# A change to a kernel

A Trainium2 kernel in Tile. Each change is traced through the code before it is run; then its result is given, and at the end why.

## The inputs

From the reference program:

~~~python
D_MODEL = 2048
BATCH = 1
SEQ = 256
DEPTH = 1
N_MEM = 256
HG_HEADS = 16
HG_KDIM = 128
HG_VDIM = 128
D_HG = HG_HEADS * HG_KDIM
D_HG_V = HG_HEADS * HG_VDIM
M2_HEADS = 32
M2_HEADDIM = 64
D_M2 = M2_HEADS * M2_HEADDIM
M2_GROUPS = 8
M2_DSTATE = 128
M2_CONV = 4
D_XBC = D_M2 + 2 * M2_GROUPS * M2_DSTATE
CHUNK = 64
XA_HEADS = 4
XA_HEADDIM = D_MODEL // XA_HEADS
D_FF = 5632
FFN_CONV = 3
NORM_EPS = 1e-6
M2_NORM_EPS = 1e-5
LB_FLOOR = 1e-30
IN_SPLITS = (D_HG, D_HG, D_HG_V, D_HG_V, D_M2, D_XBC, M2_HEADS, D_MODEL, D_MODEL)
N_IN = D_HG + D_HG + D_HG_V + D_HG_V + D_M2 + D_XBC + M2_HEADS + D_MODEL + D_MODEL
kernel_name = "hybrid_hgrn2_mamba2_gated_xattn_convglu"
_drawn_inputs = setup_inputs
def setup_inputs(seed: int = 0) -> dict:
    key = jax.random.key(seed)
    ks = jax.random.split(key, 32)
    L = DEPTH
    f32 = jnp.float32
    def nrm(k, shape, scale):
        return jax.random.normal(k, shape, f32) * scale
    dt0 = jnp.exp(jax.random.uniform(ks[8], (L, M2_HEADS), f32) * (math.log(0.1) - math.log(0.001))
                  + math.log(0.001))
    return {
        "x": nrm(ks[0], (BATCH, SEQ, D_MODEL), 1.0),
        "mem": nrm(ks[1], (BATCH, N_MEM, D_MODEL), 1.0),
        "mix_norm_g": 1.0 + nrm(ks[2], (L, D_MODEL), 0.02),
        "w_in": nrm(ks[3], (L, D_MODEL, N_IN), D_MODEL ** -0.5),
        "hg_lb_logits": 1.0 + nrm(ks[4], (L, D_HG), 0.3),
        "hg_norm_g": 1.0 + nrm(ks[5], (L, D_HG_V), 0.02),
        "m2_conv_w": nrm(ks[6], (L, M2_CONV, D_XBC), M2_CONV ** -0.5),
        "m2_conv_b": nrm(ks[7], (L, D_XBC), 0.02),
        "m2_dt_bias": dt0 + jnp.log(-jnp.expm1(-dt0)),
        "m2_A_log": jnp.log(jax.random.uniform(ks[9], (L, M2_HEADS), f32, 1.0, 16.0)),
        "m2_D": 1.0 + nrm(ks[10], (L, M2_HEADS), 0.1),
        "m2_norm_g": 1.0 + nrm(ks[11], (L, D_M2), 0.02),
        "w_branch_hg": nrm(ks[12], (L, D_HG_V, D_MODEL), D_HG_V ** -0.5),
        "w_branch_m2": nrm(ks[13], (L, D_M2, D_MODEL), D_M2 ** -0.5),
        "w_out": nrm(ks[14], (L, D_MODEL, D_MODEL), D_MODEL ** -0.5),
        "mem_norm_g": 1.0 + nrm(ks[15], (D_MODEL,), 0.02),
        "xa_norm_g": 1.0 + nrm(ks[16], (L, D_MODEL), 0.02),
        "xa_wq": nrm(ks[17], (L, D_MODEL, D_MODEL), D_MODEL ** -0.5),
        "xa_wkv": nrm(ks[18], (L, D_MODEL, 2 * D_MODEL), D_MODEL ** -0.5),
        "xa_wo": nrm(ks[19], (L, D_MODEL, D_MODEL), D_MODEL ** -0.5),
        "ffn_norm_g": 1.0 + nrm(ks[20], (L, D_MODEL), 0.02),
        "ffn_w_up": nrm(ks[21], (L, D_MODEL, 2 * D_FF), D_MODEL ** -0.5),
        "ffn_conv_w": nrm(ks[22], (L, FFN_CONV, D_FF), FFN_CONV ** -0.5),
        "ffn_conv_b": nrm(ks[23], (L, D_FF), 0.02),
        "ffn_w_down": nrm(ks[24], (L, D_FF, D_MODEL), D_FF ** -0.5),
        "final_norm_g": 1.0 + nrm(ks[25], (D_MODEL,), 0.02),
    }
def setup_inputs(seed=0):
    import zlib
    import numpy as np
    out = dict(_drawn_inputs(seed))
    spreads = {}
    factors = {'hg_norm_g': 5.746,
     'm2_conv_b': 4.096,
     'm2_norm_g': 6.069,
     'mem_norm_g': 8.0,
     'xa_norm_g': 8.0,
     'ffn_norm_g': 4.325,
     'ffn_conv_b': 6.233,
     'final_norm_g': 2.725}
    for name, (base, spread) in spreads.items():
        noise = np.random.default_rng([zlib.crc32(name.encode()), seed]).standard_normal(out[name].shape)
        drawn = base * np.exp(spread * noise) if base else spread * noise
        out[name] = __import__('jax').numpy.asarray(drawn.astype(out[name].dtype))
    for name, factor in factors.items():
        out[name] = (out[name] * factor).astype(out[name].dtype)
    return out
~~~

## The kernel

This version passes the check below. Parts that the changes do not touch are left out, as marked.

~~~python
from contextlib import ExitStack
import numpy as np
import concourse.bass as bass
import concourse.tile as tile
from concourse import mybir
from concourse._compat import with_exitstack
F32 = mybir.dt.float32
F32R = mybir.dt.float32r
I32 = mybir.dt.int32
U8 = mybir.dt.uint8
AF = mybir.ActivationFunctionType
ALU = mybir.AluOpType
AX = mybir.AxisListType
PSUM = bass.MemoryType.PSUM
DRAM = bass.MemoryType.DRAM
P = 128
T = 256
D = 2048
KD = D // P
FF = 5632
KF = FF // P
HEADS = 16
GROUPS = 8
EPS = 1e-6
M2_EPS = 1e-5
LN2 = 0.6931471805599453
LEVELS = (1, 2, 4, 8, 16, 32, 64)
PCOLS = {}
# ... lines 29 to 34 left out
NPAR = _off
SMALL = 5
B = 32
NS = 6
NST = 7
def down_steps(half):
    rest = list(range(NST, KF // 2))
    if half:
        rest = rest[-4:] + rest[:-4]
    steps = []
    for s, ordinary in enumerate((3, 2, 1, 2, 1, 1, 1) if half else (2, 2, 2, 2, 2, 2, 1)):
        steps += [(False, rest.pop(0)) for _ in range(ordinary)] + [(True, s)]
    return steps + [(False, k) for k in rest]
MASKW = SMALL * B
CONSTW = P + T + P + B
@with_exitstack
def hybrid_trunk(ctx, tc, xT, memT, par, cst, msk, w_k0, w_ka, w_va, w_hg, w_hv, w_hog, w_ghg, w_bhg, w_dt,
                 w_z, w_m2, w_gm2, w_bm2, w_out, w_q, w_o, w_up, w_dn, fin_g, outT):
    nc = tc.nc
    V, S, G, PE = nc.vector, nc.scalar, nc.gpsimd, nc.tensor
    cp = ctx.enter_context(tc.tile_pool(name="cp", bufs=1))
    dp = ctx.enter_context(tc.tile_pool(name="dp", bufs=1, space=DRAM))
    big = ctx.enter_context(tc.tile_pool(name="big", bufs=1))
    wp = ctx.enter_context(tc.tile_pool(name="wp", bufs=3))
    pj = ctx.enter_context(tc.tile_pool(name="pj", bufs=4, space=PSUM))
    pl = ctx.enter_context(tc.tile_pool(name="pl", bufs=2, space=PSUM))
    pm_ = ctx.enter_context(tc.tile_pool(name="pmisc", bufs=2, space=PSUM))
    pin = []
    def mm(*args, **kwargs):
        ins = PE.matmul(*args, **kwargs)
        if pin:
            tc.keep_in_program_order(ins)
    order = [w_ka[n] for n in range(KD - NS)]
    order += [w_hv[0, i] for i in range(4)] + [w_hog[0, i] for i in range(4)]
    for h in range(1, HEADS, 2):
        order += [w_hg[h - 1 + i // 2, i % 2] for i in range(4)]
        q = h // 4 + 1
        tok = w_ghg[h % 4 // 2] if q == HEADS // 4 else w_hog[q] if h % 4 == 1 else w_hv[q]
        order += [tok[i] for i in range(4)]
    order += [w_dt[0]] + [w_z[0, i] for i in range(4)] + [w_m2[0, i] for i in range(4)]
    for c in range(4):
        order += [w_ghg[c, i] for i in range(4) if c >= 2] + [w_bhg[c, i] for i in range(4)]
    for g in range(1, GROUPS):
        order += [w_z[g // 2, i] for i in range(4) if g % 2 == 0] + [w_m2[g, i] for i in range(4)]
    NF = 2
    order += [w_gm2[c, i] for c in range(NF) for i in range(4)]
    for c in range(4):
        order += [w_bm2[c, i] for i in range(4)]
        if c + NF < 4:
            order += [w_gm2[c + NF, i] for i in range(4)]
    order += [w_out[n] for n in range(KD)]
    order += [w_q[n] for n in range(KD)]
# ... lines 87 to 92 left out
    AHEAD = 2
    WB = 5
    ready = []
    state = {"issued": 0, "used": 0}
    def halves(w, c, d, table=None):
        raw, cols, parts = w
        half = (cols // 256) * 128
        a, b = (0, half) if c < half else (half, cols)
        if c == a:
            hi = wp.tile([P, 1024], F32R, name="hi", bufs=WB)
            lo = wp.tile([P, 1024], F32R, name="lo", bufs=WB)
            parts.append((a, b, hi, lo))
        _, _, hi, lo = parts[-1]
        if table:
            with tc.tile_critical():
                nc.scalar.preload_act_table_set(table)
                S.copy(out=hi[:, c - a:d - a], in_=raw[:, c:d])
        else:
            S.copy(out=hi[:, c - a:d - a], in_=raw[:, c:d])
        V.tensor_tensor(out=lo[:, c - a:d - a], in0=raw[:, c:d],
                        in1=hi[:, c - a:d - a].bitcast(F32), op=ALU.subtract)
    def fetch(pool=wp, name="raw", bufs=3):
        src = order[state["issued"]]
        state["issued"] += 1
        w = (pool.tile([P, 2048], F32, name=name, bufs=bufs), src.shape[1], [])
        return src, w
    def issue():
# ... lines 120 to 123 left out
        if seven:
            ready.append(seven_forms(w[0]))
            return
        half = (cols // 256) * 128
        last = state["issued"] == len(order) - KF // 2 + 2
        halves(w, 0, half, "natural_log_exp_and_others" if last else None)
        halves(w, half, cols)
        ready.append(w[2])
    def seven_forms(raw):
        b11, b22, b12, b21 = [raw[:, 512 * i:512 * (i + 1)] for i in range(4)]
        forms = []
        def both(c, d):
            hi = wp.tile([P, 1024], F32R, name="hi", bufs=WB)
            lo = wp.tile([P, 1024], F32R, name="lo", bufs=WB)
            S.copy(out=hi[:, 0:d - c], in_=raw[:, c:d])
            V.tensor_tensor(out=lo[:, 0:d - c], in0=raw[:, c:d], in1=hi[:, 0:d - c].bitcast(F32),
                            op=ALU.subtract)
            forms.extend((hi[:, i:i + 512], lo[:, i:i + 512]) for i in range(0, d - c, 512))
# ... lines 142 to 151 left out
    def step():
        pin.append(True)
        for gen in list(background):
            if next(gen, False) is False:
                background.remove(gen)
        pin.pop()
    def drain():
        while background:
            step()
    def pause(n):
        for _ in range(n):
            yield True
    def prefetch(ahead):
        while state["issued"] < min(state["used"] + ahead, len(order)):
            issue()
    def weights():
        step()
        prefetch(1 + AHEAD)
        state["used"] += 1
        parts = ready.pop(0)
        return parts if state["used"] - 1 in sums else viewer(parts)
    def viewer(parts):
        def view(j, width):
            for a, b, hi, lo in parts:
                if a <= j * width < b:
                    o = j * width - a
                    return hi[:, o:o + width], lo[:, o:o + width]
        return view
# ... lines 180 to 192 left out
    def mm_run(ps, w, items, first, last, low_first=False):
        hl_run(ps, [(*w(j, P), hl) for j, hl in items], first, last, low_first)
    def project(hl):
        w = weights()
        ps = pj.tile([P, 512], F32, name="proj")
        mm_run(ps, w, [(k, hl[:, k, :]) for k in range(KD)], True, True, state["used"] % 2 == 0)
        return ps
    def project_tok(hl):
        ps = [pj.tile([P, 512], F32, name="proj") for _ in range(2)]
        for i in range(4):
            w = weights()
            for j in range(4):
                k = 4 * i + j
                wh, wl = w(j, 512)
                for g in range(2):
                    x1 = hl[:, k, g * P:(g + 1) * P]
                    x2 = hl[:, k, T + g * P:T + (g + 1) * P]
                    mm(ps[g], lhsT=x1, rhs=wh, start=(k == 0), stop=False)
                    mm(ps[g], lhsT=x1, rhs=wl, start=False, stop=False)
                    mm(ps[g], lhsT=x2, rhs=wh, start=False, stop=(k == KD - 1))
        return ps
    def join(pool, ps, out):
        tmp = pool.tile([P, T], F32, name="jt", bufs=2)
        S.copy(out=tmp, in_=ps[:, T:2 * T])
        V.tensor_tensor(out=out, in0=ps[:, 0:T], in1=tmp, op=ALU.add)
    def join_add(pool, ps, res, out):
        tmp = pool.tile([P, T], F32, name="jt", bufs=2)
        V.tensor_tensor(out=out, in0=ps[:, 0:T], in1=res, op=ALU.add)
        S.copy(out=tmp, in_=ps[:, T:2 * T])
        V.tensor_tensor(out=out, in0=out, in1=tmp, op=ALU.add)
    def split_scaled(dst, src, g):
        S.activation(out=dst[:, 0:T], in_=src, func=AF.Copy, scale=g)
        V.scalar_tensor_tensor(out=dst[:, T:2 * T], in0=src, scalar=g, in1=dst[:, 0:T].bitcast(F32),
                               op0=ALU.mult, op1=ALU.subtract)
    def split(dst, src):
        S.copy(out=dst[..., 0:T], in_=src)
        V.tensor_tensor(out=dst[..., T:2 * T], in0=src, in1=dst[..., 0:T].bitcast(F32), op=ALU.subtract)
    def rsqrt(out, ps, scale, eps_t):
        S.activation(out=out, in_=ps, func=AF.Ln, bias=eps_t, scale=scale)
        S.activation(out=out, in_=out, func=AF.Exp, scale=-0.5)
    def sumsq(pool, acc, src, first):
        if first:
            S.activation(out=acc, in_=src, func=AF.Square)
        else:
            sq = pool.tile([P, T], F32, name="sq", bufs=2)
            S.activation(out=sq, in_=src, func=AF.Square)
            V.tensor_tensor(out=acc, in0=acc, in1=sq, op=ALU.add)
    def row_rsqrt(pool, out, acc):
        ps = pm_.tile([P, 512], F32, name="misc")
        mm(ps[:, 0:T], lhsT=ones, rhs=acc, start=True, stop=True)
        rsqrt(out, ps[:, 0:T], 1.0 / D, eps_t)
    def col_rsqrt(out, acc):
        ps = pm_.tile([P, 512], F32, name="misc")
        for g in range(2):
            mm(ps[:, g:g + 1], lhsT=acc[:, g * P:(g + 1) * P], rhs=ones[:, 0:1],
                      start=True, stop=True)
        rsqrt(out, ps[:, 0:2], 1.0 / D, eps_t)
    s1 = big.tile([P, KD, 512], F32R, name="s1")
    s2 = big.tile([P, KD, 512], F32R, name="s2")
    par_t = cp.tile([P, NPAR], F32, name="par_t")
    cst_t = cp.tile([P, CONSTW], F32, name="cst_t")
    msk_t = cp.tile([P, MASKW], U8, name="msk_t")
    ones = cp.tile([P, P], F32, name="ones")
    eps_t = cp.tile([P, 1], F32, name="eps_t")
    eps2_t = cp.tile([P, 1], F32, name="eps2_t")
# ... lines 258 to 260 left out
    def pc(name, i=0, n=1):
        o, _ = PCOLS[name]
        return par_t[:, o + i:o + i + n]
# ... lines 264 to 267 left out
    kT_d = dp.tile([P, KD, T], F32, name="kT_d")
    h2_d = dp.tile([KD, P, T], F32, name="h2_d")
    rows_d = dp.tile([T, D], F32, name="rows_d")
    cum_d = dp.tile([32, T], F32, name="cum_d")
    r_mc = cp.tile([P, 2], F32, name="r_mc")
    with tc.tile_pool(name="st", bufs=1) as st:
        mraw = st.tile([P, KD, T], F32, name="mraw")
        xraw = big.tile([P, KD, T], F32, name="h")
        mski = st.tile([P, MASKW], I32, name="mski")
        macc = st.tile([P, T], F32, name="macc")
        xacc = st.tile([P, T], F32, name="xacc")
        r_mb = st.tile([P, T], F32, name="r_mb")
        r_xb = st.tile([P, T], F32, name="r_xb")
        nc.scalar.dma_start(out=par_t[:, 0:7 * KD], in_=par[:, 0:7 * KD])
        nc.scalar.preload_act_table_set("natural_log_exp_and_others")
        wps = pm_.tile([P, 512], F32, name="misc")
        for _ in range(8):
            mm(wps[:, 0:P], lhsT=ones, rhs=ones, start=True, stop=True)
        pss = [pj.tile([P, 512], F32, name="proj") for _ in range(4)] \
            + [pl.tile([P, 512], F32, name="lev") for _ in range(NS - 4)]
        W = NS * P
        def first_block(k, raw):
            split_scaled(s1[:, k, :], mraw[:, k, :], pc("mem_g", k))
            hi = wp.tile([P, 1024], F32R, name="hi", bufs=WB)
            lo = wp.tile([P, 1024], F32R, name="lo", bufs=WB)
            for c, d in ((0, W // 2), (W // 2, W)) if k < 2 else ((0, W),):
                S.copy(out=hi[:, c:d], in_=raw[:, c:d])
                V.tensor_tensor(out=lo[:, c:d], in0=raw[:, c:d], in1=hi[:, c:d].bitcast(F32),
                                op=ALU.subtract)
            sumsq(st, macc, mraw[:, k, :], k == 0)
            return hi, lo
        def column(n, k):
            c = slice(n * P, (n + 1) * P)
            return parts[k][0][:, c], parts[k][1][:, c], s1[:, k, :]
        parts = {}
        for kk in range(KD // 2):
            raw = st.tile([P, 2 * W], F32, name="raw0", bufs=4)
            if kk == 0:
                for k in range(2):
                    nc.sync.dma_start(out=mraw[:, k, :], in_=memT[:, k, :])
                    nc.sync.dma_start(out=raw[:, k * W:(k + 1) * W],
                                      in_=w_k0[kk, :, k * W:(k + 1) * W])
            else:
                nc.sync.dma_start(out=mraw[:, 2 * kk:2 * kk + 2, :], in_=memT[:, 2 * kk:2 * kk + 2, :])
                nc.sync.dma_start(out=raw, in_=w_k0[kk])
# ... lines 313 to 324 left out
        for n in range(KD):
            ps = pss[n] if n < len(pss) else project(s1)
            if n == 0:
                row_rsqrt(st, r_mb, macc)
# ... lines 329 to 341 left out
            if n >= 10:
                for k in range((n - 10) * KD // 6, (n - 9) * KD // 6):
                    u = st.tile([P, T], F32, name="u", bufs=2)
# ... lines 345 to 347 left out
            kt = st.tile([P, T], F32, name="kt", bufs=2)
# ... lines 349 to 352 left out
        lb = st.tile([P, 4, KD], F32, name="lb")
        V.tensor_tensor(out=lb[:, 0], in0=pc("lb", 0, KD), in1=pc("lb", 0, KD), op=ALU.subtract)
        S.activation(out=lb[:, 0], in_=lb[:, 0], func=AF.Exp)
        V.reciprocal(out=lb[:, 1], in_=lb[:, 0])
        V.tensor_tensor(out=lb[:, 0], in0=lb[:, 0], in1=lb[:, 1], op=ALU.mult)
        V.tensor_tensor(out=lb[:, 1], in0=lb[:, 0], in1=lb[:, 0], op=ALU.subtract)
        qsc = cp.tile([P, KD], F32, name="qsc")
# ... lines 360 to 363 left out
        S.activation(out=lb[:, 3], in_=lb[:, 2], func=AF.Ln)
        lnl = cp.tile([P, KD], F32, name="lnl")
        nlnl = cp.tile([P, KD], F32, name="nlnl")
        V.tensor_scalar(out=lnl, in0=lb[:, 3], scalar1=-60.0 * LN2, scalar2=None, op0=ALU.add)
        V.tensor_scalar(out=nlnl, in0=lnl, scalar1=-1.0, scalar2=None, op0=ALU.mult)
    pm = big.tile([P, 2, D], F32, name="h")
    mx = ctx.enter_context(ExitStack())
    mp = mx.enter_context(tc.tile_pool(name="mp", bufs=1))
    ab = [mp.tile([P, 3 * P], F32, name=f"a{i}") for i in range(2)]
    for a in ab:
        G.memset(a, 0.0)
    def softplus_neg_abs(x, w, absolute=False):
        if not absolute:
            S.activation(out=w, in_=x, func=AF.Abs)
            x = w
        S.activation(out=w, in_=x, func=AF.Exp, scale=-1.0)
        S.activation(out=w, in_=w, func=AF.Ln, bias=1.0)
    def free(t, off, dims):
        return bass.AP(t.tensor, t.offset + off, [list(t.ap[0])] + [list(d) for d in dims])
    def hg_values():
        ps = project_tok(s2)
        v = mp.tile([P, 2, 512], F32, name="vc", bufs=2)
        for g in range(2):
            S.copy(out=v[:, g, :], in_=ps[g])
        return v
    def hg_gates():
        ps = project_tok(s2)
        w = mp.tile([P, 2, 512], F32, name="sz", bufs=2)
        sg = mp.tile([P, 2, 512], F32, name="sg", bufs=2)
        for g in range(2):
            S.activation(out=w[:, g, :], in_=ps[g], func=AF.Abs)
            S.activation(out=sg[:, g, :], in_=ps[g], func=AF.Relu, scale=-1.0)
        softplus_neg_abs(w, w, absolute=True)
        V.tensor_tensor(out=sg, in0=sg, in1=w, op=ALU.add)
        S.activation(out=sg, in_=sg, func=AF.Exp, scale=-1.0)
        return sg
    def hg_project(h):
        ps = project(s2)
        kq = mp.tile([P, 2, T], F32, name="kq", bufs=2)
        tmp = mp.tile([P, T], F32, name="jt", bufs=2)
        S.activation(out=tmp, in_=ps[:, T:2 * T], func=AF.Copy, scale=qsc[:, h:h + 1])
        V.scalar_tensor_tensor(out=kq[:, 1, :], in0=ps[:, 0:T], scalar=qsc[:, h:h + 1], in1=tmp,
                               op0=ALU.mult, op1=ALU.add)
        ps = project(s2)
        zz = mp.tile([P, 1, T], F32, name="sz", bufs=2)
        join(mp, ps, zz[:, 0, :])
        return kq, zz
    def turned(y, n, name):
        yq = mp.tile([P, 64 * n], F32, name="yq", bufs=1)
        V.transpose(out=yq, in_=y)
        yd = dp.tile([n * B, T], F32, name=name, bufs=4)
        for b in range(P // B):
            G.dma_start(out=yd.rearrange("(n i) (b f) -> b i n f", i=B, b=P // B)[b],
                        in_=yq[b * B:(b + 1) * B, :].rearrange("i (n f) -> i n f", n=n))
        return yd
    def split_turned(dst, yc, g):
        y = mp.tile([P, T], F32, name="jt", bufs=2)
        S.activation(out=y.rearrange("p (g b t) -> p g b t", b=P // B, g=2),
                     in_=yc.rearrange("p (b g t) -> p g b t", b=P // B, g=2), func=AF.Copy, scale=g)
        split(dst, y)
    def hg_scan(h, kq, zz, v, sg):
        hv = slice((h % 4) * P, (h % 4 + 1) * P)
        yield from pause(2 * (h % 2))
        w = mp.tile([P, 2, T], F32, name="w", bufs=1)
        S.activation(out=w[:, 0, :], in_=zz[:, 0, :], func=AF.Abs)
        S.activation(out=w[:, 1, :], in_=zz[:, 0, :], func=AF.Abs, bias=nlnl[:, h:h + 1])
        softplus_neg_abs(w, w, absolute=True)
        lf = mp.tile([P, T], F32, name="lf", bufs=1)
# ... lines 432 to 435 left out
        bb = mp.tile([P, 2, T], F32, name="bb", bufs=1)
        V.tensor_tensor_scan(out=bb[:, 1, :], data0=smask, data1=lf, initial=0.0,
                             op0=ALU.mult, op1=ALU.add)
        S.mul(out=bb[:, 0, :], in_=bb[:, 1, :], mul=-1.0)
        t = mp.tile([P, T], F32, name="t", bufs=1)
        V.scalar_tensor_tensor(out=t, in0=zz[:, 0, :], scalar=0.0, in1=w[:, 0, :],
                               op0=ALU.max, op1=ALU.add)
        S.activation(out=kq[:, 0, :], in_=t, func=AF.Exp, scale=-1.0)
        ql = mp.tile([P, T // B, B + B // 2], F32, name="ql", bufs=1)
        q1 = ql[:, :, B:B + B // 2]
        S.copy(out=ql[:, :, 0:B], in_=kq[:, 1, :].rearrange("p (b t) -> p b t", t=B))
        S.activation(out=q1, in_=free(lf, 1, [(B, T // B), (2, B // 2)]), func=AF.Exp)
        e = [mp.tile([P, 3, T], F32, name=f"e{j}", bufs=1) for j in range(2)]
        lev = {hw: e[i // 3][:, i % 3, :] for i, hw in enumerate(LEVELS[1:])}
        for j in range(2):
            for hw in LEVELS[1 + 3 * j:4 + 3 * j]:
                nb = T // (2 * hw)
                V.tensor_tensor(out=lev[hw].rearrange("p (n c i) -> p n c i", c=2, i=hw),
                                in0=free(bb, 0, [(2 * hw, nb), (T + hw, 2), (1, hw)]),
                                in1=free(bb, hw - 1, [(2 * hw, nb), (T, 2), (0, hw)]),
                                op=ALU.subtract)
            S.activation(out=e[j], in_=e[j], func=AF.Exp)
        ec = mp.tile([P, T], F32, name="ec", bufs=1)
        S.activation(out=ec[:, 0:P], in_=bb[:, 0, 0:P], func=AF.Exp, bias=bb[:, 1, P - 1:P])
        S.activation(out=ec[:, P:T], in_=bb[:, 1, P:T], func=AF.Exp)
        yield True
        V.tensor_tensor(out=q1, in0=q1, in1=free(kq, T + 1, [(B, T // B), (2, B // 2)]), op=ALU.mult)
        for hw in LEVELS[1:]:
# ... lines 464 to 468 left out
        V.tensor_tensor(out=ecv, in0=ecv, in1=free(kq, 0, [(T + P, 2), (1, P)]), op=ALU.mult)
        yield from pause(2)
        a = ab[h % 2]
        lp = pl.tile([P, 512], F32, name="lev")
        ep = pl.tile([P, 512], F32, name="lev")
# ... lines 474 to 498 left out
        S.copy(out=a[:, P:2 * P], in_=ep[:, 0:P])
        sm = mp.tile([P, 2, B], F32, name="sm", bufs=1)
# ... lines 501 to 512 left out
        for g in range(2):
            V.tensor_copy(out=a[0:2 * B, 2 * g * P + 2 * B:2 * g * P + 4 * B],
                          in_=lp[g * 2 * B:(g + 1) * 2 * B, o64:o64 + 2 * B])
        for blk in range(P // B):
            rows = slice(blk * B, (blk + 1) * B)
            V.tensor_copy(out=free(a[rows, :], blk * B, [(2 * P, 2), (1, B)]), in_=sm[rows])
        gap = 4 if h + 1 < HEADS else 2
        yield from pause(gap)
        ps = pm_.tile([P, 512], F32, name="misc")
        mm(ps[:, 0:P], lhsT=a[:, 0:P], rhs=v[:, 0, hv], start=True, stop=True)
        mm(ps[:, P:T], lhsT=a[:, P:T], rhs=v[:, 0, hv], start=True, stop=False)
        mm(ps[:, P:T], lhsT=a[:, T:3 * P], rhs=v[:, 1, hv], start=False, stop=True)
        y = mp.tile([P, T], F32, name="y", bufs=1)
        yv = y.rearrange("p (b g c) -> p g b c", g=2, c=B)
        pv = ps[:, 0:T].rearrange("p (g b c) -> p g b c", g=2, c=B)
        V.tensor_tensor(out=yv, in0=pv, in1=sg[:, :, hv].rearrange("p g (b c) -> p g b c", c=B),
                        op=ALU.mult)
        r = mp.tile([P, 4], F32, name="rt", bufs=2)
        for g in range(2):
            S.activation(out=pv[:, g], in_=yv[:, g], func=AF.Square, accum_out=r[:, g:g + 1])
        rsqrt(r[:, 2:4], r[:, 0:2], 1.0 / P, eps_t)
        for g in range(2):
            S.activation(out=yv[:, g], in_=yv[:, g], func=AF.Copy, scale=r[:, 2 + g:3 + g])
        yd = turned(y, P // B, "y_d")
        yc = mp.tile([P, T], F32, name="yc", bufs=2)
        G.dma_start(out=yc, in_=yd)
        yield from pause(gap)
        split_turned(yh[:, h, :], yc, pc("hg_g", h))
    yh = big.tile([P, KD, 512], F32R, name="s1")
    vs, sgs = [hg_values()], [hg_gates()]
    for h in range(HEADS):
        background.append(hg_scan(h, *hg_project(h), vs[h // 4], sgs[h // 4]))
        if h % 2 and h // 4 + 1 == HEADS // 4:
            c = h % 4 // 2
            for g, ps in enumerate(project_tok(s2)):
                S.copy(out=pm[:, g, c * 512:(c + 1) * 512], in_=ps)
        elif h % 4 == 1:
            sgs.append(hg_gates())
        elif h % 4 == 3:
            vs.append(hg_values())
    dt_tok = cp.tile([P, 2, 32, 2], F32, name="dt_tok")
    cum_tok = cp.tile([P, 2, 32], F32, name="cum_tok")
    def m2_dt():
        ps = project(s2)
        rows = mp.tile([P, 2, T], F32, name="bb", bufs=1)
        raw, cum = rows[:, 0, :], rows[:, 1, :]
# ... lines 559 to 561 left out
        w = mp.tile([P, T], F32, name="lf", bufs=1)
        softplus_neg_abs(raw[0:32], w[0:32])
        V.scalar_tensor_tensor(out=raw[0:32], in0=raw[0:32], scalar=0.0, in1=w[0:32],
                               op0=ALU.max, op1=ALU.add)
        an = mp.tile([P, 1], F32, name="an", bufs=1)
        S.activation(out=an[0:32], in_=pc("alog")[0:32], func=AF.Exp)
        V.tensor_scalar(out=w[0:32], in0=raw[0:32], scalar1=an[0:32], scalar2=-1.0,
                        op0=ALU.mult, op1=ALU.mult)
        one = mp.tile([P, T], F32, name="r", bufs=1)
        V.memset(one[0:32], 1.0)
        V.tensor_tensor_scan(out=cum[0:32], data0=one[0:32], data1=w[0:32], initial=0.0,
                             op0=ALU.mult, op1=ALU.add)
        nc.sync.dma_start(out=cum_d, in_=cum[0:32])
        background.append(m2_dt_rows(raw, cum))
    def m2_dt_rows(raw, cum):
        yield from pause(2)
        ps = pm_.tile([P, 512], F32, name="misc")
        for g in range(2):
            for o, x in ((0, raw), (64, cum)):
                ins = PE.transpose(ps[:, o + 32 * g:o + 32 * g + 32], x[0:32, g * P:(g + 1) * P],
                                   eye[0:32, 0:32])
                tc.keep_in_program_order(ins)
        V.tensor_copy(out=dt_tok, in_=free(ps, 0, [(32, 2), (1, 32), (0, 2)]))
        V.tensor_copy(out=cum_tok, in_=ps[:, 64:128].rearrange("p (g h) -> p g h", g=2))
    def m2_chunk(g, i):
        return 2 * g + i if i < 2 else (16 + g if i == 2 else 24 + g)
    def m2_gates():
        zt = mp.tile([P, 2, 512], F32, name="sg", bufs=2)
        for q, ps in enumerate(project_tok(s2)):
            S.copy(out=zt[:, q, :], in_=ps)
        return zt
    def m2_project(g):
        sz = mp.tile([P, 4, T], F32, name="sz", bufs=2)
        cb = mp.tile([P, 4, T], F32, name="vc", bufs=2)
        nc.sync.dma_start(out=cb, in_=cum_d[4 * g:4 * g + 4, :].partition_broadcast(P))
        for i in range(4):
            c = m2_chunk(g, i)
            ps = project(s2)
            raw = mp.tile([P, T], F32, name="t", bufs=1)
            join(mp, ps, raw)
            o = sz[:, i, :]
            S.activation(out=o, in_=raw, func=AF.Identity, bias=pc("m2_cb", c),
                         scale=pc("m2_cw", 4 * c + 3))
            for s in range(1, 4):
                V.scalar_tensor_tensor(out=o[:, s:T], in0=raw[:, 0:T - s],
                                       scalar=pc("m2_cw", 4 * c + 3 - s), in1=o[:, s:T],
                                       op0=ALU.mult, op1=ALU.add)
        return sz, cb
    def m2_scan(g, sz, cb, zt):
        yield from pause(0 if g in (0, GROUPS - 1) else 1 + 2 * (g % 2))
        xc = mp.tile([P, 2 * T], F32, name="w", bufs=1)
        xv = xc.rearrange("p (m i t) -> p i m t", i=2, t=B)
        S.activation(out=xv, in_=sz[:, 0:2, :].rearrange("p i (m t) -> p i m t", t=B), func=AF.Silu)
        S.activation(out=sz[:, 2:4, :], in_=sz[:, 2:4, :], func=AF.Silu)
        if g % 2 == 0:
            S.activation(out=zt, in_=zt, func=AF.Silu)
        yd = turned(xc, T // B, "x_d")
        x = mp.tile([P, 2, T], F32, name="kq", bufs=2)
        G.dma_start(out=x, in_=yd.rearrange("(q p) c -> p q c", p=P))
        lm = [mp.tile([P, 2, 3 * P], F32, name=f"e{j}", bufs=1) for j in range(2)]
        for j in range(4):
            hd = 4 * g + j
            l = lm[j // 2][:, j % 2, :]
            S.activation(out=l[:, 0:T], in_=cb[:, j, :], func=AF.Relu, scale=-1.0,
                         bias=cum_tok[:, 0, hd:hd + 1])
            S.activation(out=l[:, T:3 * P], in_=cb[:, j, P:T], func=AF.Relu, scale=-1.0,
                         bias=cum_tok[:, 1, hd:hd + 1])
        for j in range(2):
            S.activation(out=lm[j], in_=lm[j], func=AF.Exp, scale=-1.0)
        yield from pause(2)
        bm, cm = sz[:, 2, :], sz[:, 3, :]
        ps = pm_.tile([P, 512], F32, name="misc")
        mm(ps[:, 0:T], lhsT=bm[:, 0:P], rhs=cm, start=True, stop=True)
        mm(ps[:, T:3 * P], lhsT=bm[:, P:T], rhs=cm[:, P:T], start=True, stop=True)
        cbm = ab[g % 2]
        own = [(2 * P, 2), (1, P)]
        V.tensor_tensor(out=free(cbm, 0, own), in0=free(ps, 0, own),
                        in1=free(tri, 0, [(0, 2), (1, P)]), op=ALU.mult)
        S.copy(out=cbm[:, P:T], in_=ps[:, P:T])
        for j in range(2):
            V.tensor_tensor(out=lm[j], in0=lm[j], in1=free(cbm, 0, [(0, 2), (1, 3 * P)]),
                            op=ALU.mult)
        xd = mp.tile([P, 2, T], F32, name="bb", bufs=1)
        for q in range(2):
            V.tensor_tensor(out=xd[:, q, :].rearrange("p (i b c) -> p i b c", i=2, c=B),
                            in0=x[:, q, :].rearrange("p (b i c) -> p i b c", i=2, c=B),
                            in1=free(dt_tok, 64 * q + 8 * g, [(4, 2), (1, 4), (0, B)]), op=ALU.mult)
        yield True
        yp = pm_.tile([P, 512], F32, name="misc")
        for j in range(4):
            rows = slice(64 * (j % 2), 64 * (j % 2) + 64)
            o = (j // 2) * T
            mm(yp[rows, o:o + T], lhsT=xd[:, 0, 64 * j:64 * j + 64], rhs=lm[j // 2][:, j % 2, 0:T],
                      start=True, stop=False)
            mm(yp[rows, o + P:o + T], lhsT=xd[:, 1, 64 * j:64 * j + 64],
                      rhs=lm[j // 2][:, j % 2, T:3 * P], start=False, stop=True)
        y = mp.tile([P, 2 * T], F32, name="kq", bufs=2)
        yv = y.rearrange("p (m i t) -> p i m t", i=2, t=B)
        for i in range(2):
            V.scalar_tensor_tensor(out=yv[:, i], in0=xv[:, i], scalar=pc("m2_d", 2 * g + i),
                                   in1=yp[:, i * T:(i + 1) * T].rearrange("p (m t) -> p m t", t=B),
                                   op0=ALU.mult, op1=ALU.add)
        yd = turned(y, T // B, "x_d")
        yt = mp.tile([P, 2, T], F32, name="bb", bufs=1)
        G.dma_start(out=yt, in_=yd.rearrange("(q p) c -> p q c", p=P))
        yield from pause(2)
        y = mp.tile([P, 2 * T], F32, name="kq", bufs=2)
        r = mp.tile([P, 4], F32, name="rt", bufs=2)
        z0 = g % 2 * T
        yv = y.rearrange("p (n q c) -> p q n c", q=2, c=B)
        for q in range(2):
            V.tensor_tensor(
# ... lines 674 to 678 left out
        rsqrt(r[:, 2:4], r[:, 0:2], 1.0 / T, eps2_t)
        for q in range(2):
            S.activation(out=yv[:, q], in_=yv[:, q], func=AF.Copy, scale=r[:, 2 + q:3 + q])
        yd = turned(y, T // B, "x_d")
        yc = mp.tile([P, 2, T], F32, name="yc", bufs=2)
        G.dma_start(out=yc, in_=yd.rearrange("(i p) t -> p i t", p=P))
        yield from pause(2)
        for i in range(2):
            split_turned(ym[:, 2 * g + i, :], yc[:, i, :], pc("m2_g", 2 * g + i))
    def gate():
        ps = project_tok(s2)
        sg = mp.tile([P, 2, 512], F32, name="sz", bufs=2)
        for g in range(2):
            S.activation(out=sg[:, g, :], in_=ps[g], func=AF.Sigmoid)
        return sg
    m2_dt()
    zt = m2_gates()
    scan = m2_scan(0, *m2_project(0), zt)
    for c in range(4):
        o = pm[:, :, c * 512:(c + 1) * 512]
        if c < 2:
            sg = o
            S.activation(out=o, in_=o, func=AF.Sigmoid)
        else:
            sg = gate()
        if c == 3:
            background.append(scan)
        ps = project_tok(yh)
        for g in range(2):
            V.tensor_tensor(out=o[:, g, :], in0=ps[g], in1=sg[:, g, :], op=ALU.mult)
    ym = big.tile([P, KD, 512], F32R, name="s1")
    for g in range(1, GROUPS):
        if g % 2 == 0:
            zt = m2_gates()
        background.append(m2_scan(g, *m2_project(g), zt))
    def turn(c):
        for j in range(2):
            tp = pl.tile([P, 512], F32, name="lev")
            for i in range(2):
                for g in range(2):
                    n = 4 * c + 2 * j + i
                    ins = PE.transpose(tp[:, i * T + g * P:i * T + (g + 1) * P],
                                       pm[:, g, n * P:(n + 1) * P], eye)
                    tc.keep_in_program_order(ins)
            split(mg[:, 4 * c + 2 * j:4 * c + 2 * j + 2, :], tp.rearrange("p (n t) -> p n t", n=2))
    def turn_later(c, steps):
        yield from pause(steps)
        turn(c)
    sgs = [gate() for c in range(NF)]
    for c in range(4):
        if c == 2:
            mg = big.tile([P, KD, 512], F32R, name="s2")
            background.append(turn_later(0, 2))
        elif c == 3:
            background += [turn_later(1, 1), turn_later(2, 2)]
        ps = project_tok(ym)
        sg = sgs[c]
        for g in range(2):
            V.tensor_tensor(out=sg[:, g, :], in0=ps[g], in1=sg[:, g, :], op=ALU.mult)
            o = pm[:, g, c * 512:(c + 1) * 512]
            V.tensor_tensor(out=o, in0=o, in1=sg[:, g, :], op=ALU.add)
        if c + NF < 4:
            sgs.append(gate())
    drain()
    background.append(turn_later(3, 1))
    mx.close()
    xp = ctx.enter_context(ExitStack())
    ap = xp.enter_context(tc.tile_pool(name="ap", bufs=1))
    h1 = big.tile([P, KD, T], F32, name="h")
    u2 = big.tile([P, KD, 512], F32R, name="s1")
    acc = ap.tile([P, T], F32, name="acc", bufs=1)
    pss = [pj.tile([P, 512], F32, name="proj") for _ in range(4)]
# ... lines 751 to 756 left out
    for n in range(KD):
        if n % 2 == 0:
            xr = ap.tile([P, 2, T], F32, name="xr", bufs=2)
            nc.sync.dma_start(out=xr, in_=xT[:, n:n + 2, :])
        ps = pss[n] if n < 4 else project(mg)
        join_add(ap, ps, xr[:, n % 2, :], h1[:, n, :])
        split_scaled(u2[:, n, :], h1[:, n, :], pc("xa_g", n))
        sumsq(ap, acc, h1[:, n, :], n == 0)
    r_qc = ap.tile([P, 2], F32, name="r_qc")
    col_rsqrt(r_qc, acc)
    qs_c = ap.tile([P, 2], F32, name="qs_c")
    V.tensor_scalar(out=qs_c, in0=r_qc, scalar1=512.0 ** -0.5, scalar2=None, op0=ALU.mult)
    m2s = big.tile([P, KD, 512], F32R, name="s2")
    pTs = []
    def attend(h, qT, kT):
        yield True
        prs = []
        for g in range(2):
            ps = pm_.tile([P, 512], F32, name="misc")
            hl_run(ps, [(qT[:, c, g * P:(g + 1) * P], qT[:, c, T + g * P:T + (g + 1) * P],
                         kT[:, c, :]) for c in range(4)], True, True)
            pr = ap.tile([P, T], F32, name="pr", bufs=2)
            join(ap, ps, pr)
            mxv = ap.tile([P, 4], F32, name="mxv", bufs=2)
            V.tensor_reduce(out=mxv[:, 0:1], in_=pr, axis=AX.X, op=ALU.max)
            V.tensor_scalar(out=mxv[:, 1:2], in0=mxv[:, 0:1], scalar1=qs_c[:, g:g + 1],
                            scalar2=-1.0, op0=ALU.mult, op1=ALU.mult)
            S.activation(out=pr, in_=pr, func=AF.Exp, bias=mxv[:, 1:2],
                         scale=qs_c[:, g:g + 1], accum_out=mxv[:, 2:3])
            V.reciprocal(out=mxv[:, 3:4], in_=mxv[:, 2:3])
            V.tensor_scalar(out=pr, in0=pr, scalar1=mxv[:, 3:4], scalar2=None, op0=ALU.mult)
            prs.append(pr)
        yield True
        pT = ap.tile([P, 2, 512], F32R, name="pT", bufs=4)
        for g in range(2):
            tp = pl.tile([P, 512], F32, name="lev")
# ... lines 793 to 797 left out
            V.tensor_tensor(out=pT[:, :, T + g * P:T + (g + 1) * P], in0=tv, in1=hi.bitcast(F32),
                            op=ALU.subtract)
        pTs.append(pT)
    def weigh(h, v):
        for c in range(4):
            cs = slice(c * P, (c + 1) * P)
            ps = pm_.tile([P, 512], F32, name="misc")
            hl_run(ps, [(v[:, 2 * m, cs], v[:, 2 * m + 1, cs], pTs[h][:, m, :]) for m in range(2)],
                   True, True)
            o = ap.tile([P, T], F32, name="o", bufs=2)
            join(ap, ps, o)
            split(oh[:, 4 * h + c, :], o)
            if c == 1:
                yield True
    for h in range(4):
        kr = ap.tile([P, 4, T], F32, name="kr", bufs=1)
        nc.sync.dma_start(out=kr, in_=kT_d[:, 4 * h:4 * h + 4, :])
        kT = ap.tile([P, 4, 512], F32R, name="kH", bufs=2)
        S.copy(out=kT[:, :, 0:T], in_=kr)
        V.tensor_tensor(out=kT[:, :, T:2 * T], in0=kr, in1=kT[:, :, 0:T].bitcast(F32),
                        op=ALU.subtract)
        qT = ap.tile([P, 4, 512], F32R, name="qT", bufs=1)
        for c in range(4):
            k = 4 * h + c
            if c % 2 == 0:
                mr = ap.tile([P, 2, T], F32, name="xr", bufs=2)
                nc.sync.dma_start(out=mr, in_=memT[:, k:k + 2, :])
            ps = project(u2)
            q = ap.tile([P, T], F32, name="o", bufs=2)
            join(ap, ps, q)
            split(qT[:, c, :], q)
            split_scaled(m2s[:, k, :], mr[:, c % 2, :], pc("mem_g", k))
        background.append(attend(h, qT, kT))
    oh = big.tile([P, KD, 512], F32R, name="s1")
    for h in range(4):
        ps = project_tok(m2s)
        v = ap.tile([P, 4, 512], F32R, name="kH", bufs=2)
        for m in range(2):
            r = r_mc[:, m:m + 1]
            S.activation(out=v[:, 2 * m, :], in_=ps[m], func=AF.Copy, scale=r)
            V.scalar_tensor_tensor(out=v[:, 2 * m + 1, :], in0=ps[m], scalar=r,
                                   in1=v[:, 2 * m, :].bitcast(F32), op0=ALU.mult, op1=ALU.subtract)
        background.append(weigh(h, v))
    drain()
    u3 = big.tile([P, KD, 512], F32R, name="s2")
    acc = ap.tile([P, T], F32, name="acc", bufs=1)
    for n in range(KD):
        ps = project(oh)
        join_add(ap, ps, h1[:, n, :], h1[:, n, :])
        ht = ap.tile([P, T], F32, name="o", bufs=2)
# ... lines 848 to 851 left out
    r_f = cp.tile([P, T], F32, name="r_f")
    row_rsqrt(ap, r_f, acc)
    xp.close()
    fp = ctx.enter_context(tc.tile_pool(name="fp", bufs=1))
    ha = fp.tile([P, KF - 24, 512], F32R, name="ha")
    hb = big.tile([P, 8, 512], F32R, name="h")
    hc = big.tile([P, KD, 512], F32R, name="s1")
# ... lines 859 to 861 left out
    fu = fx.enter_context(tc.tile_pool(name="fu", bufs=1))
    h2_sq = h2_d.rearrange("n (b i) t -> i (n b) t", i=B)
    for c in range(KF):
# ... lines 865 to 870 left out
        g = fu.tile([P, T], F32, name="g", bufs=1)
        join(fu, ps, g)
        V.tensor_tensor(out=g, in0=g, in1=r_f, op=ALU.mult)
        gc = fu.tile([P, T], F32, name="gc", bufs=2)
        S.activation(out=gc, in_=g, func=AF.Identity, bias=pc("f_cb", c), scale=pc("f_cw", 3 * c + 2))
        for s in range(1, 3):
            V.scalar_tensor_tensor(out=gc[:, s:T], in0=g[:, 0:T - s],
                                   scalar=pc("f_cw", 3 * c + 2 - s), in1=gc[:, s:T],
                                   op0=ALU.mult, op1=ALU.add)
        S.activation(out=gc, in_=gc, func=AF.Gelu)
        V.tensor_tensor(out=gc, in0=gc, in1=r_f, op=ALU.mult)
        ps = project(u3)
        up = fu.tile([P, T], F32, name="up", bufs=1)
# ... lines 884 to 887 left out
    fd = ctx.enter_context(tc.tile_pool(name="fd", bufs=1))
    xs = big.tile([P, NST, 3, 256], F32R, name="s2")
    def inputs(k, g):
        return hid[k][:, g * P:(g + 1) * P], hid[k][:, T + g * P:T + (g + 1) * P]
    def input_forms(s):
        k = 2 * s
        tmp = fd.tile([P, 4, 512], F32, name="c")
# ... lines 895 to 901 left out
        S.copy(out=xs[:, s, :, 0:P], in_=three)
        V.tensor_tensor(out=xs[:, s, :, P:2 * P], in0=three, in1=xs[:, s, :, 0:P].bitcast(F32),
                        op=ALU.subtract)
        S.copy(out=ha[:, k, P:T], in_=y3)
        V.tensor_tensor(out=ha[:, k, T + P:2 * T], in0=y3, in1=ha[:, k, P:T].bitcast(F32),
                        op=ALU.subtract)
    def mm_tok(ps, x, w, start=False, stop=False):
        mm(ps, lhsT=x[0], rhs=w[0], start=start, stop=False)
        mm(ps, lhsT=x[0], rhs=w[1], start=False, stop=False)
        mm(ps, lhsT=x[1], rhs=w[0], start=False, stop=stop)
    rows = outT.rearrange("(g p) c -> p g c", p=P)
    ss = fd.tile([P, 2, 5], F32, name="ss")
    for i in range(2):
        steps = down_steps(i)
        acc = [pj.tile([P, 512], F32, name="proj") for _ in range(4)]
        own = [pl.tile([P, 512], F32, name="lev") for _ in range(2)] \
            + [pm_.tile([P, 512], F32, name="misc") for _ in range(2)]
        if i:
            acc, own = own, acc
        for j, (seven, q) in enumerate(steps):
# ... lines 922 to 924 left out
            if j == 10 * i:
                gr = fd.tile([P, 1024], F32, name="gr")
# ... lines 927 to 942 left out
            elif seven:
                y1, x2, x4 = [(xs[:, q, n, 0:P], xs[:, q, n, P:2 * P]) for n in range(3)]
                a11, y3 = inputs(2 * q, 0), inputs(2 * q, 1)
                a12, a22 = inputs(2 * q + 1, 0), inputs(2 * q + 1, 1)
                one = dict(start=q == 0, stop=q == NST - 1)
                mm_tok(own[0], a11, w[0], **one)
                mm_tok(acc[1], x4, w[1])
                mm_tok(own[3], y3, w[2], **one)
                mm_tok(acc[0], a12, w[3])
                mm_tok(own[2], x2, w[4], **one)
                mm_tok(own[1], y1, w[5], **one)
                mm_tok(acc[2], a22, w[6])
            else:
                for k in range(2):
                    for b in range(4):
                        mm_tok(acc[b], inputs(2 * q + k, b // 2), w(2 * k + b % 2, 512),
                               start=j == 0 and k == 0, stop=j == len(steps) - 1 and k == 1)
            if seven and q == NST - 1:
                c = fd.tile([P, 4, 512], F32, name="c") if i == 0 else \
                    big.tile([P, 4, 512], F32, name="h")
# ... lines 963 to 967 left out
                for b in range(4):
                    hr = fd.tile([P, 512], F32, name="hr", bufs=2)
                    o = 1024 * i + b % 2 * 512
                    nc.sync.dma_start(out=hr, in_=rows_d[b // 2 * P:(b // 2 + 1) * P, o:o + 512])
                    V.tensor_tensor(out=c[:, b, :], in0=c[:, b, :], in1=hr,
                                    op=ALU.subtract if b == 2 else ALU.add)
        if i == 0:
            for b in range(4):
                g, n = b // 2, b % 2
                V.tensor_tensor(out=c[:, b, :], in0=acc[b], in1=c[:, b, :],
                                op=ALU.subtract if b == 2 else ALU.add)
                S.activation(out=acc[b], in_=c[:, b, :], func=AF.Square,
                             accum_out=ss[:, g, n:n + 1])
            first = c
    def then(ins):
        tc.keep_in_program_order(ins)
    two = wp.tile([P, 4, 512], F32, name="raw", bufs=3)
    for b, c0, c1, slot in ((0, 0, 512, 2), (1, 0, 512, 3), (2, 0, 512, 2), (3, 0, 256, 3),
# ... lines 986 to 988 left out
        then(V.tensor_tensor(out=o, in0=acc[b][:, c0:c1], in1=o,
                             op=ALU.subtract if b == 2 else ALU.add))
        then(S.activation(out=acc[b][:, c0:c1], in_=o, func=AF.Square,
                          accum_out=ss[:, g, slot:slot + 1]))
        then(V.tensor_tensor(out=two[:, b, c0:c1], in0=o, in1=gr[:, n * 512 + c0:n * 512 + c1],
                             op=ALU.mult))
        if n == 1 and (g == 0 or slot == 4):
            r = fd.tile([P, 2], F32, name="r", bufs=2)
            then(V.tensor_reduce(out=r[:, 0:1], in_=ss[:, g, 0:4 + g], axis=AX.X, op=ALU.add))
            then(S.activation(out=r[:, 1:2], in_=r[:, 0:1], func=AF.Ln, bias=eps_t, scale=1.0 / D))
            then(S.activation(out=r[:, 1:2], in_=r[:, 1:2], func=AF.Exp, scale=-0.5))
            s = r[:, 1:2]
            one = first[:, 2 * g:2 * g + 2, :]
            x, y = two[:, 2 * g, :], two[:, 2 * g + 1, :]
            if g == 0:
                then(S.activation(out=one, in_=one, func=AF.Copy, scale=s))
                then(V.tensor_scalar(out=two[:, 0:2, :], in0=two[:, 0:2, :], scalar1=s, scalar2=None,
                                     op0=ALU.mult))
            else:
                then(V.tensor_scalar(out=one, in0=one, scalar1=s, scalar2=None, op0=ALU.mult))
                then(S.activation(out=x, in_=x, func=AF.Copy, scale=s))
                then(V.tensor_scalar(out=y, in0=y, scalar1=s, scalar2=None, op0=ALU.mult))
# ... lines 1011 to 1013 left out
def _cols(w):
    k, n = w.shape
    return np.ascontiguousarray(
        w.reshape(k // P, P, n // P, P).transpose(2, 1, 0, 3)).reshape(n // P, P, k)
def _toks(w):
    k, n = w.shape
    return np.ascontiguousarray(
        w.reshape(4, k // (4 * P), P, n // 512, 512).transpose(3, 0, 2, 1, 4)
    ).reshape(n // 512, 4, P, 2048)
def _vec(v):
    return np.asarray(v).reshape(-1, P).T
def _tokens(x):
    return np.ascontiguousarray(np.asarray(x).reshape(T, KD, P).transpose(2, 1, 0))
def _layout(inp):
# ... lines 1028 to 1048 left out
    def put(name, a):
        o, w = PCOLS[name]
        par[:a.shape[0], o:o + w] = a
# ... lines 1052 to 1072 left out
    cst[:, P + T + P:] = np.tile(np.eye(B, dtype=f), (P // B, 1))
# ... lines 1074 to 1088 left out
def kernel(**inputs):
# ... lines 1090 to 1094 left out
    for name, a in arrays.items():
        feed[f"in_{name}"] = np.ascontiguousarray(a)
        args.append(nc.dram_tensor(f"in_{name}", a.shape, mybir.dt.from_np(a.dtype),
                                   kind="ExternalInput").ap())
    out = nc.dram_tensor("out", (T, D), F32, kind="ExternalOutput").ap()
# ... lines 1100 to 1104 left out
~~~

## The check

Each version is built for the chip and then run in the instruction-level simulator with its race detector on. The run must end, and the outputs must be finite and agree with the reference within bounds. A version can fail by a data race, a semaphore race, a deadlock, NaN or inf, wrong values, a read of memory that it has not written, or a refusal by the build. The simulator fills memory that was never written with NaN and refuses most reads of bytes that still belong to an earlier tile. Tile gives a tile its slot at its first write; tiles of one tag take their slots in the order in which the code first writes them, while other ready work may be reordered; a deadlock over slots is found when the kernel is built.

## Change 1, to the kernel above

~~~diff
--- before.py
+++ after.py
@@ -76,7 +76,7 @@
         order += [w_ghg[c, i] for i in range(4) if c >= 2] + [w_bhg[c, i] for i in range(4)]
     for g in range(1, GROUPS):
         order += [w_z[g // 2, i] for i in range(4) if g % 2 == 0] + [w_m2[g, i] for i in range(4)]
-    NF = 2
+    NF = 3
     order += [w_gm2[c, i] for c in range(NF) for i in range(4)]
     for c in range(4):
         order += [w_bm2[c, i] for i in range(4)]
@@ -409,7 +409,7 @@
         join(mp, ps, zz[:, 0, :])
         return kq, zz
     def turned(y, n, name):
-        yq = mp.tile([P, 64 * n], F32, name="yq", bufs=1)
+        yq = mp.tile([P, 64 * n], F32, name="yq", bufs=2)
         V.transpose(out=yq, in_=y)
         yd = dp.tile([n * B, T], F32, name=name, bufs=4)
         for b in range(P // B):
@@ -516,8 +516,7 @@
         for blk in range(P // B):
             rows = slice(blk * B, (blk + 1) * B)
             V.tensor_copy(out=free(a[rows, :], blk * B, [(2 * P, 2), (1, B)]), in_=sm[rows])
-        gap = 4 if h + 1 < HEADS else 2
-        yield from pause(gap)
+        yield from pause(4)
         ps = pm_.tile([P, 512], F32, name="misc")
         mm(ps[:, 0:P], lhsT=a[:, 0:P], rhs=v[:, 0, hv], start=True, stop=True)
         mm(ps[:, P:T], lhsT=a[:, P:T], rhs=v[:, 0, hv], start=True, stop=False)
@@ -536,7 +535,7 @@
         yd = turned(y, P // B, "y_d")
         yc = mp.tile([P, T], F32, name="yc", bufs=2)
         G.dma_start(out=yc, in_=yd)
-        yield from pause(gap)
+        yield from pause(4)
         split_turned(yh[:, h, :], yc, pc("hg_g", h))
     yh = big.tile([P, KD, 512], F32R, name="s1")
     vs, sgs = [hg_values()], [hg_gates()]
@@ -567,7 +566,7 @@
         S.activation(out=an[0:32], in_=pc("alog")[0:32], func=AF.Exp)
         V.tensor_scalar(out=w[0:32], in0=raw[0:32], scalar1=an[0:32], scalar2=-1.0,
                         op0=ALU.mult, op1=ALU.mult)
-        one = mp.tile([P, T], F32, name="r", bufs=1)
+        one = mp.tile([P, T], F32, name="jt", bufs=2)
         V.memset(one[0:32], 1.0)
         V.tensor_tensor_scan(out=cum[0:32], data0=one[0:32], data1=w[0:32], initial=0.0,
                              op0=ALU.mult, op1=ALU.add)
@@ -608,7 +607,7 @@
                                        op0=ALU.mult, op1=ALU.add)
         return sz, cb
     def m2_scan(g, sz, cb, zt):
-        yield from pause(0 if g in (0, GROUPS - 1) else 1 + 2 * (g % 2))
+        yield from pause(0 if g in (0, GROUPS - 2, GROUPS - 1) else 1 + 2 * (g % 2))
         xc = mp.tile([P, 2 * T], F32, name="w", bufs=1)
         xv = xc.rearrange("p (m i t) -> p i m t", i=2, t=B)
         S.activation(out=xv, in_=sz[:, 0:2, :].rearrange("p i (m t) -> p i m t", t=B), func=AF.Silu)
@@ -626,9 +625,11 @@
                          bias=cum_tok[:, 0, hd:hd + 1])
             S.activation(out=l[:, T:3 * P], in_=cb[:, j, P:T], func=AF.Relu, scale=-1.0,
                          bias=cum_tok[:, 1, hd:hd + 1])
-        for j in range(2):
-            S.activation(out=lm[j], in_=lm[j], func=AF.Exp, scale=-1.0)
-        yield from pause(2)
+        with tc.tile_critical():
+            nc.scalar.preload_act_table_set("natural_log_exp_and_others")
+            S.activation(out=lm[0], in_=lm[0], func=AF.Exp, scale=-1.0)
+        S.activation(out=lm[1], in_=lm[1], func=AF.Exp, scale=-1.0)
+        yield from pause(3)
         bm, cm = sz[:, 2, :], sz[:, 3, :]
         ps = pm_.tile([P, 512], F32, name="misc")
         mm(ps[:, 0:T], lhsT=bm[:, 0:P], rhs=cm, start=True, stop=True)
@@ -664,7 +665,7 @@
         yd = turned(y, T // B, "x_d")
         yt = mp.tile([P, 2, T], F32, name="bb", bufs=1)
         G.dma_start(out=yt, in_=yd.rearrange("(q p) c -> p q c", p=P))
-        yield from pause(2)
+        yield from pause(3)
         y = mp.tile([P, 2 * T], F32, name="kq", bufs=2)
         r = mp.tile([P, 4], F32, name="rt", bufs=2)
         z0 = g % 2 * T
@@ -682,12 +683,12 @@
         yd = turned(y, T // B, "x_d")
         yc = mp.tile([P, 2, T], F32, name="yc", bufs=2)
         G.dma_start(out=yc, in_=yd.rearrange("(i p) t -> p i t", p=P))
-        yield from pause(2)
+        yield from pause(4 if g + 1 < GROUPS else 3)
         for i in range(2):
             split_turned(ym[:, 2 * g + i, :], yc[:, i, :], pc("m2_g", 2 * g + i))
-    def gate():
+    def gate(name="sz"):
         ps = project_tok(s2)
-        sg = mp.tile([P, 2, 512], F32, name="sz", bufs=2)
+        sg = mp.tile([P, 2, 512], F32, name=name, bufs=2)
         for g in range(2):
             S.activation(out=sg[:, g, :], in_=ps[g], func=AF.Sigmoid)
         return sg
@@ -698,7 +699,7 @@
         o = pm[:, :, c * 512:(c + 1) * 512]
         if c < 2:
             sg = o
-            S.activation(out=o, in_=o, func=AF.Sigmoid)
+            tc.keep_in_program_order(S.activation(out=o, in_=o, func=AF.Sigmoid))
         else:
             sg = gate()
         if c == 3:
@@ -724,7 +725,7 @@
     def turn_later(c, steps):
         yield from pause(steps)
         turn(c)
-    sgs = [gate() for c in range(NF)]
+    sgs = [gate("sg" if c == 2 else "sz") for c in range(NF)]
     for c in range(4):
         if c == 2:
             mg = big.tile([P, KD, 512], F32R, name="s2")
@@ -738,7 +739,7 @@
             o = pm[:, g, c * 512:(c + 1) * 512]
             V.tensor_tensor(out=o, in0=o, in1=sg[:, g, :], op=ALU.add)
         if c + NF < 4:
-            sgs.append(gate())
+            sgs.append(gate("sg"))
     drain()
     background.append(turn_later(3, 1))
     mx.close()
~~~

### Trace

1. The hunks, in diff order.
 - `NF` 2→3: the `w_gm2`/`w_bm2` order, and the number of early gates.
 - `yq`: 2 slots, up to 2048 B each.
 - `hg_scan`: `gap` becomes 4 for head 15 as well (two places).
 - `m2_dt`: `one` moves from tag `r` to `jt` (2 slots, [128,256] F32).
 - `m2_scan`: start pause 0 for g=6; a critical section with a table preload and `lm[0]` Exp; pauses 2→3, 2→3, 2→4 (3 for g=7).
 - `gate(name)`: tag `sz` or `sg`.
 - Sigmoid on `pm` kept in program order.
 - Gates 2 and 3 use tag `sg`.

2. Weight order. `order` now holds gm2 0,1,2, then bm2 0, gm2 3, bm2 1,2,3. The code calls `gate` three times, then `project_tok(ym)` for c=0, then `gate("sg")` because 0+3<4. For c=1, 1+3<4 is false. The sequences agree, and `sgs[3]` exists before c=3 reads it. Both loops use the same `NF`.

3. Head 15. Is `yh[:, 15]` written before `project_tok(yh)` reads it? After the append come 4 weights calls (`project_tok(s2)`), 1 in `m2_dt`, 4 in `m2_gates` and 4 in `m2_project(0)`, which is 13. On printed lines the generator yields at 1,2; runs its first section at 3, the next at 4, the matrix section at 6, the `ps` matmuls at 10, and the split at 14. The read of k=15 follows step 17. Three steps remain; lines of `hg_scan` are left out, and any yields there would use that margin.
 Slots: `vs[3]` and `sgs[3]` are now read at 10. `cb` for g=0 and the first `zt` are written before that, and take the slots of `vs[2]` and `sgs[2]`, whose last heads are over. No cycle arises.

4. `one` in tag `jt`. The shape equals the other `jt` tiles. `V.memset(one[0:32], 1.0)` writes exactly the partitions that the scan reads, `data0=one[0:32]`. It is one live tile beside at most one other `jt`, and every other one is consumed in the section that makes it.

5. The m2 timeline. Take step 0 where scan 0 is appended. The appends fall at 0, 8, 16, 20, 28, 32, 40, 44; the three gates take 45–56, and `project_tok(ym)` c=0 takes 57–60. From the first section s1, the others run at s1+3, +4, +7 and +11 (+10 for g=7).
 - g=0: 1,4,5,8,12.
 - g=1: 12,15,16,19,23.
 - g=2: 18,21,22,25,29.
 - g=3: 24,27,28,31,35.
 - g=4: 30,33,34,37,41.
 - g=5: 36,39,40,43,47.
 - g=6: 41,44,45,48,52.
 - g=7: 45,48,49,52,55.

6. Are the `ym` writes traced before their reads? g=7 splits into `ym[14]` and `ym[15]` at 55; they are read after step 60. g=6 finishes at 52 and g=5 at 47, both before 57. Scan 0 first writes `ym` at 12, after `ym = big.tile` at 4, and the last `yh` read is at 4. Every k is covered.

7. Single-slot tags. `w`, `e0` and `e1` live from the first section to the third. g=6 ends at 45, and g=7 begins at 45; `step` walks `list(background)` in append order, so scan 6's third section comes first. g=5 ends at 40 and g=6 begins at 41.
 `bb` holds `xd` from the second section and `yt` until the fourth. g=5 has 39–43, g=6 has 44–48, g=7 starts at 48 after scan 6's fourth section has read `yt`. That is again list order. Had g=7 run one step earlier, its `xd` would have preceded that read; it does not.

8. Two-slot tags. `kq`: at 45 scan 6 makes `y` and scan 7 makes `x`; at 48 scan 6 makes `y` while `x` of g=7 is live, and the `y` of 45 is gone. `yc`: g=6 has 48–52, g=7 begins at 52 after it. `vc`: `cb` of g=7 is loaded before step 41 while `cb` of g=6 is live; `cb` of g=5 ended at 36. `sz`: project 7 writes from 41, with `sz` of g=5 free at 39; gate 0 writes after 48 (g=6 free at 44); gate 1 after 52 (g=7 free at 48).

9. Gates in `sg`. Gate 2 writes after 56. The slots held `zt` of g=4, last read by scan 5 at 43, and `zt` of g=6, last read by scan 7 at 52. Gate 3 writes after 64 into the other slot. Both have shape [P,2,512], like `zt`. Tag order is zt6, gate 2, gate 3, and no reader of zt6 is traced later.
 `mg` takes tag `s2` at c=2, after gate 3's last read of `s2` at 64.

10. The critical section. It holds the preload and `lm[0]` Exp, both on ScalarE. The Relus that first write `lm[0]` lie earlier, so no slot is requested inside. The named set contains exp, as the Trainium skill's ScalarE page lists it, so this Exp does not meet a missing function. `lm[1]` Exp outside and the later Silu depend on the build, which puts a load before each activation that needs one. The data written are unchanged.

11. The kept Sigmoid. It reads and writes `pm` columns that head 13's and head 15's copies filled earlier. It depends on nothing traced later, so keeping program order closes no cycle. The multiply that follows reads the same bytes through `sg = o`; Tile tracks this.

12. Space. The growth is 2048 B for `yq`, less 1024 B for `r`. The Trainium skill gives about 208 KiB. `big` 81920; `wp` 24576+40960=65536. `mp`: a 3072, vc/sz/sg 24576, kq 4096, jt 2048, yq 4096, w 2048, lf 1024, bb 2048, t 1024, ql 1536, e 6144, ec 1024, sm 256, y 1024, rt 64, yc 4096, an 32, which is 58208. Together 205664, leaving about 7,200. `cp` has cst 2176, ones 512, msk 160, dt 512, cum 256, r_f 1024, small tiles near 290, and `par_t`, whose width is left out; the visible names suggest about 450 columns, 1824 B. That makes about 6750, so roughly 400 B stay free. The unseen columns and tiles keep this from being exact, but the printed parts fit.

13. DRAM tiles. Each `x_d` tile is read back by the very next `G.dma_start`. Two `yq` slots only relax a wait, and Tile supplies the semaphores.

14. Weighing. No printed line gives a fault. The riskiest new access is scan 7's `xd` in `bb` at step 48 beside scan 6's `yt`; list order in `step` closes it. For data, the `yh[:, 15]` split at 14 against its read after 17 is closed by the count. What remains is the narrow space total and the unseen yields of `hg_scan`. The forecast is a pass.

Verdict before the run: it passes the check (chance of passing: 86 in 100).

### Result

The version passed the check. It also gave the right result on a Trainium2 chip.

## Why change 1 passed

A near version deadlocked:

~~~text
DeadlockException: Deadlock detected!
Tile w_9882 (needed by I-9883, InstActivation from kernel.py::613) is waiting for a slot of tag 'w' (without tag= or offset=, a tile's tag is its name) of pool 'mp' (bufs=1); all of that tag's slots are held by w_9670.
Tile sz_10284 (needed by I-10285, InstActivation from kernel.py::693) is waiting for a slot of tag 'sz' (without tag= or offset=, a tile's tag is its name) of pool 'mp' (bufs=2); all of that tag's slots are held by sz_10084, sz_9608.
[cut]
~~~

From that version to this one:

~~~diff
--- before.py
+++ after.py
@@ -608,5 +608,5 @@
         return sz, cb
     def m2_scan(g, sz, cb, zt):
-        yield from pause(0 if g in (0, GROUPS - 1) else 1 + 2 * (g % 2))
+        yield from pause(0 if g in (0, GROUPS - 2, GROUPS - 1) else 1 + 2 * (g % 2))
         xc = mp.tile([P, 2 * T], F32, name="w", bufs=1)
         xv = xc.rearrange("p (m i t) -> p i m t", i=2, t=B)
~~~

The hand-over that the message names is tag `w`, `bufs=1`, between scans 6 and 7; `e0`, `e1` and `bb` are just as tight between them. `xc` is written in a scan's first section and still read in its third, through `in0=xv[:, i]`. With `pause(0 if g in (0, GROUPS - 2, GROUPS - 1) ...)`, counting from the append of scan 0, scan 6 runs sections at 41, 44, 45, 48, 52 and scan 7 starts at 45. `step()` walks `list(background)` in append order, so scan 6's last use of `w` is traced before scan 7's first write.

In the near version scan 6 starts one step later: 42, 45, 46, 49, 53. Scan 7 then asks for `w` at 45, before the reader at 46. The message shows this: `w_9882` waits and `w_9670` holds the slot.

The cycle likely closes through `kq`. The `V.scalar_tensor_tensor` that would release `w_9670` also makes the first write of scan 6's `kq` tile `y`. Tiles of one tag are first written in code order, so scan 7's `x`, also `kq`, must come first; it is loaded from the transposed `w_9882`. The message does not name `kq`. The waiting `sz_10284` is likely downstream.

The rule is the statement of Tile's slot order under "The check", applied to the code; the message confirms the stuck tag.

The trace in hindsight. The forecast was right. Step 7 decided it: "g=6 ends at 45, and g=7 begins at 45", closed by append order; recounting from the appends at 40 and 44 gives the same. Step 14 ranked `bb` at 48 above `w` at 45, though the near version's message names `w`; both hand-overs rest on the same list order. Step 3 rested on unseen lines of `hg_scan`, step 12 on a guessed width of `par_t`, and step 10 partly on the build's table loads. The build and the correct result settle that the space fits and that head 15's values arrive in time. The right result on the chip settles the table loads for that run.

To carry over. When start pauses or section gaps of interleaved generators change, list each scan's section steps and check, for every single-slot tag, that the old tile's last reader is traced before the next tile's first write, using append order for ties. Where it is not, look for a reader that also first-writes a tile of another shared tag.
